# A change to a kernel

A Trainium2 kernel in raw Bass. Each change is traced through the code before it is run; then its result is given, and at the end why.

## The inputs

From the reference program:

~~~python
D_MODEL = 1024
BATCH = 1
SEQ = 512
DEPTH = 1
HEAD_DIM = 64
ATTN_GROUPS = ((128, 1), (512, 4), (2048, 16))
HEADS_PER_GROUP = 4
N_ATTN_HEADS = HEADS_PER_GROUP * len(ATTN_GROUPS)
ATTN_WIDTH = N_ATTN_HEADS * HEAD_DIM
ATTN_OUT_WIDTH = HEADS_PER_GROUP * HEAD_DIM
CONV_WIDTH = D_MODEL
CONV_K = 3
N_BUCKETS = 32
MAX_DISTANCE = 2048
N_EXPERTS = 32
TOP_K = 4
D_EXPERT = D_MODEL
SWIGLU_LIMIT = 7.0
SWIGLU_ALPHA = 1.702
MOE_BLOCK = 128
EPS = 1e-6
IN_SPLITS = (CONV_WIDTH, CONV_WIDTH, CONV_WIDTH, ATTN_WIDTH, ATTN_WIDTH, ATTN_WIDTH, D_MODEL, D_MODEL)
IN_WIDTH = sum(IN_SPLITS)
IN_CUTS = tuple(int(c) for c in np.cumsum(IN_SPLITS)[:-1])
kernel_name = "hybrid_gated_conv_dilated_attn_moe"
_drawn_inputs = setup_inputs
def setup_inputs(seed: int = 0) -> dict:
    key = jax.random.key(seed)
    ks = jax.random.split(key, 20)
    f32 = jnp.float32
    nrm = lambda k, shape, scale: jax.random.normal(k, shape, f32) * scale
    return {
        "x": nrm(ks[0], (BATCH, SEQ, D_MODEL), 1.0),
        "norm1_g": 1.0 + nrm(ks[1], (DEPTH, D_MODEL), 0.01),
        "w_in": nrm(ks[2], (DEPTH, D_MODEL, IN_WIDTH), D_MODEL ** -0.5),
        "q_norm_g": 1.0 + nrm(ks[3], (DEPTH, HEAD_DIM), 0.01),
        "k_norm_g": 1.0 + nrm(ks[4], (DEPTH, HEAD_DIM), 0.01),
        "rel_bias": nrm(ks[5], (N_BUCKETS, N_ATTN_HEADS), 0.1),
        "conv_w": nrm(ks[6], (DEPTH, CONV_K, CONV_WIDTH), CONV_K ** -0.5),
        "w_branch_conv": nrm(ks[7], (DEPTH, CONV_WIDTH, D_MODEL), CONV_WIDTH ** -0.5),
        "w_branch_attn": nrm(ks[8], (DEPTH, ATTN_OUT_WIDTH, D_MODEL), ATTN_OUT_WIDTH ** -0.5),
        "w_out": nrm(ks[9], (DEPTH, D_MODEL, D_MODEL), D_MODEL ** -0.5),
        "norm2_g": 1.0 + nrm(ks[10], (DEPTH, D_MODEL), 0.01),
        "w_router": nrm(ks[11], (DEPTH, D_MODEL, N_EXPERTS), D_MODEL ** -0.5),
        "b_router": nrm(ks[12], (DEPTH, N_EXPERTS), 0.01),
        "w_gate_up": nrm(ks[13], (DEPTH, N_EXPERTS, D_MODEL, 2 * D_EXPERT), D_MODEL ** -0.5),
        "b_gate_up": nrm(ks[14], (DEPTH, N_EXPERTS, 2 * D_EXPERT), 0.01),
        "w_down": nrm(ks[15], (DEPTH, N_EXPERTS, D_EXPERT, D_MODEL), D_EXPERT ** -0.5),
        "b_down": nrm(ks[16], (DEPTH, N_EXPERTS, D_MODEL), 0.01),
    }
def setup_inputs(seed=0):
    import zlib
    import numpy as np
    out = dict(_drawn_inputs(seed))
    spreads = {}
    factors = {'q_norm_g': 6.342, 'k_norm_g': 8.0, 'rel_bias': 2.986, 'b_gate_up': 8.0, 'b_down': 8.0}
    for name, (base, spread) in spreads.items():
        noise = np.random.default_rng([zlib.crc32(name.encode()), seed]).standard_normal(out[name].shape)
        drawn = base * np.exp(spread * noise) if base else spread * noise
        out[name] = __import__('jax').numpy.asarray(drawn.astype(out[name].dtype))
    for name, factor in factors.items():
        out[name] = (out[name] * factor).astype(out[name].dtype)
    return out
~~~

## The kernel

This version passes the check below. Parts that the changes do not touch are left out, as marked.

~~~python
import math
from contextlib import ExitStack
import numpy as np
import concourse.bass as bass
from concourse import mybir
F32 = mybir.dt.float32
F32R = mybir.dt.float32r
BF16 = mybir.dt.bfloat16
U32 = mybir.dt.uint32
ALU = mybir.AluOpType
ACT = mybir.ActivationFunctionType
AX = mybir.AxisListType
P = 128
D = 1024
S = 512
NB = S // P
# ... lines 17 to 23 left out
NE = 32
TOPK = 4
# ... lines 26 to 34 left out
MAXOVER = S * TOPK // (P + 1)
MAXBLK = NE + MAXOVER
NCOL = MAXBLK + 1
OUT_OF_RANGE = 1 << 14
RAW = 3
UN = 4
XRAW, XUN = 6, 8
CH = 2048
# ... lines 43 to 51 stand in the diff
    c[:, C_ID:C_ID + P] = np.eye(P)
    c[:, C_TRI:C_TRI + P] = p[:, None] < p[None, :]
    c[:, C_BLK:C_BLK + P] = (p[:, None] // DH == p[None, :] // DH) / DH
    c[:, C_ONE:C_ONE + P] = 1.0
    c[:, C_IOTA:C_IOTA + P] = p[None, :] + 1
# ... lines 57 to 65 stand in the diff
    d = np.maximum(dist.astype(np.float32), np.float32(1.0))
    large = exact + (np.log(d / np.float32(exact)) / np.float32(math.log(MAXDIST / exact))
                     * np.float32(BUCKETS - exact)).astype(np.int32)
    return np.where(dist < exact, dist, np.minimum(large, BUCKETS - 1))
def bucket_rows():
# ... lines 71 to 79 left out
    return rows.reshape(BUCKETS + 1, -1)
# ... lines 81 to 93 left out
CPE = 12
# ... lines 95 to 130 left out
    for kind, n in STEPS:
# ... lines 132 to 148 left out
EV = {(kind, i): n for n, (kind, i, _, _) in enumerate(EVENTS)}
FREED = []
for _kind, _i, _bank, _eng in EVENTS:
    FREED.append((_eng, 1 + sum(e == _eng for e, _ in FREED)))
# ... lines 153 to 156 left out
BEFORE = []
for _n, _e in enumerate(EVENTS):
    BEFORE.append(max((m for m in range(_n) if EVENTS[m][2] == _e[2]), default=None))
def hybrid_block(nc, x, norm1_g, w_in, q_norm_g, k_norm_g, rel_bias, conv_w, w_branch_conv,
# ... lines 161 to 163 left out
    with ctx:
        def sb(name, shape, dt=F32):
            return ctx.enter_context(nc.sbuf_tensor(name, shape, dt))
        def sem(name):
            return ctx.enter_context(nc.semaphore(name))
# ... lines 169 to 175 stand in the diff
        w_lo = sb("w_lo", [P, UN, UH], F32R)
        zT = sb("zT", [P, 2, KD, S], F32R)
        oT = sb("oT", [P, 2, 2, S], F32R)
        r1 = sb("r1", [P, 4 * D])
        r2 = sb("r2", [P, 6 * D])
        r3 = sb("r3", [P, 9 * 512])
        work = sb("work", [P, 4 * D])
# ... lines 183 to 189 stand in the diff
        ublk = sb("ublk", [P, NCOL + 2], U32)
        with nc.sbuf_tensor("hT", [P, 2, KD, S], F32R) as hT:
            pass
        more_raw = sb("more_raw", [P, XRAW - RAW, CH])
        xT = sb("xT", [P, 2 * KD, P], F32R)
        ident = cst[:, C_ID:C_ID + P]
        ones = cst[:, C_ONE:C_ONE + P]
# ... lines 197 to 200 left out
        xs = r1[:, 0:D]
        ysb = r1[:, D:2 * D]
        bdn = r1[0:NE, 2 * D:3 * D]
        gT = r1[0:NE, 3 * D:3 * D + S]
        qk = r2[:, :].rearrange("p (j s) -> p j s", j=2 * QT)
        ya = r2[:, 0:4 * D].rearrange("p (k s) -> p k s", k=KD)
        x2 = r2[:, 0:4 * D].rearrange("p (b d) -> p b d", b=NB)
# ... lines 208 to 212 left out
        ohk = tail[:, 0:512].rearrange("p (b k e) -> p b k e", b=NB, k=TOPK)
        msk = tail[:, 512:640].rearrange("p (b e) -> p b e", b=NB)
        k4 = tail[:, 640:768].rearrange("p (b e) -> p b e", b=NB)
        gmat = tail[:, 768:896].rearrange("p (b e) -> p b e", b=NB)
# ... lines 217 to 224 left out
        gate = tail[:, 1824:1840].rearrange("p (b k) -> p b k", b=NB)
# ... lines 226 to 255 left out
        bk_A, bk_B, bk_D, bk_T = 0, 2, 4, 6
# ... lines 257 to 296 left out
        top4_ok, gate_exp_ok, chosen_ok, ranks_pe = [sem(n) for n in ("top4_ok", "gate_exp_ok", "chosen_ok", "ranks_pe")]
        blocks_ok, offsets_pe, tables_ok, over_ok = [sem(n) for n in ("blocks_ok", "offsets_pe", "tables_ok", "over_ok")]
        down_bias_in, gates_ok, gT_pe, gT_ok, down_bias_pe, x2_biased = [
            sem(n) for n in ("down_bias_in", "gates_ok", "gT_pe", "gT_ok", "down_bias_pe", "x2_biased")]
# ... lines 301 to 311 left out
        act_ok = sem("act_ok")
        y_ok = sem("y_ok")
        y_out = sem("y_out")
# ... lines 315 to 324 stand in the diff
            return 4 * g + (1 + which)
        def hi_tile(g, which):
            return 4 * g + which
        def unit_base(g):
            return UF if isinstance(g, int) and g == 0 else UPE * g + (UF - 8)
        w_in_v = w_in[0].rearrange("(k p) n -> p k n", p=P)
        w_bc_v = w_branch_conv[0].rearrange("(k p) n -> p k n", p=P)
# ... lines 332 to 340 stand in the diff
            if name == "wba":
                return w_ba_v
            if name == "wbc":
# ... lines 344 to 347 left out
        def raw_unit(n, slot):
            half = raw[:, slot, UH * (n % 2):UH * (n % 2) + UH]
            if n < UF and CHUNKS[n // 2][0] == "wba":
                return raw[:, slot, :].rearrange("p (k n) -> p k n", k=2)[:, :, 512 * (n % 2):512 * (n % 2) + 512]
            return half
        def expert_raw(g, c):
            q = c if isinstance(g, int) and g == 0 else c - 4
            slot = (q + RAW) % XRAW
            nth = (CPE // XRAW) * g + (q // XRAW + 1)
            return (raw[:, slot, :] if slot < RAW else more_raw[:, slot - RAW, :]), slot, nth
# ... lines 358 to 373 left out
        def _(sp):
            sp.dma_start(bk_sb, buckets).then_inc(bk_in, 16)
            sp.dma_start(relm[0:BUCKETS, :], rel_bias).then_inc(bk_in, 16)
            sp.dma_start(cst[:, :], consts).then_inc(c_in, 16)
            for b in range(NB):
                sp.dma_start(xin[:, b, :], x_v[:, b, :]).then_inc(x_in[b], 16)
            sp.wait_ge(records_ok, 1)
            sp.dma_start(slot_dram.rearrange("(p c) i -> p c i", p=P), slots[:, 2:NCOL + 2, :]).then_inc(slots_set, 16)
# ... lines 382 to 401 left out
            for c in range(RAW, NF):
# ... lines 403 to 407 left out
                if CHUNKS[c] == ("wo", 3):
                    sp.wait_ge(merged_ok, KD)
                    for b in range(NB):
                        sp.dma_start(x2[:, b, :], x_v[:, b, :]).then_inc(x2_in, 16)
                    sp.dma_start(g2b, bass.AP(
                        norm2_g.tensor, norm2_g.offset, [[0, P], [1, D]])).then_inc(g2_in, 16)
                    sp.dma_start(wr_sb, w_router[0].rearrange("(k p) e -> p k e", p=P)).then_inc(wr_in, 16)
                    sp.dma_start(br_sb, bass.AP(b_router.tensor, b_router.offset, [[0, P], [1, NE]])).then_inc(wr_in, 16)
# ... lines 416 to 444 left out
            sp.dma_start(bdn, b_down[0]).then_inc(down_bias_in, 16)
# ... lines 446 to 450 left out
            nblk = sp.value_load(ublk[0:1, NCOL:NCOL + 1], min_val=NE, max_val=MAXBLK)
            with sp.If(nblk > NE):
                with sp.Fori(NE, nblk) as g:
                    e = sp.value_load(ublk[0:1, bass.ds(g, 1)], min_val=0, max_val=NE - 1)
                    before = sp.value_load(ublk[0:1, bass.ds(g - 1, 1)], min_val=0, max_val=NE - 1)
                    for c in range(CPE):
                        load_expert(g, c, e if c < 8 else before)
# ... lines 458 to 474 stand in the diff
                before = BEFORE[ev]
                if before is not None:
                    eng, n = FREED[before]
# ... lines 478 to 491 left out
            pe.transpose(ps[:, 7, 0:34 + KD], stage, ident[0:34 + KD, 0:34 + KD]).then_inc(pe_small, 1)
# ... lines 493 to 640 left out
            pe.matmul(ps[:, 3, NE:2 * NE], nb_all, ident[0:NE, 0:NE], start=False, stop=True).then_inc(offsets_pe, 1)
# ... lines 642 to 655 left out
            nblk = pe.value_load(ublk[0:1, NCOL:NCOL + 1], min_val=NE, max_val=MAXBLK)
            def gate_up(g, j):
# ... lines 658 to 661 left out
                if k == 0:
                    for s in range(2):
                        pe.matmul(ps[:, base + s, :], sel[:, bass.ds(g, 1), :],
                                  bpart[:, D * s + 512 * half:D * s + 512 * half + 512],
# ... lines 666 to 671 left out
            def down(g, pos, k):
                wh, wl = expert_unit(0, pos), expert_unit(1, pos)
                pe.wait_ge(split_lo, unit_base(g) + (pos + 1))
                for s in range(2):
                    c = slice(512 * s, 512 * s + 512)
                    last = three(ps[:, bk_D + s, :], aTh[:, k, :], aTl[:, k, :], wh[:, c], wl[:, c],
                                 k == 0, k == KD - 1)
                last.then_inc(used, 1)
            def next_rows(g, half):
                if half == 0:
                    pe.wait_ge(xs_in, 16 * g + 32)
# ... lines 683 to 690 stand in the diff
                pe.wait_ge(turned_read, tile(g, BEGIN))
                for j in range(16):
                    if j == 8:
# ... lines 694 to 701 left out
                pe.wait_ge(y_ok, 2 * g)
# ... lines 703 to 709 left out
            pe.wait_ge(turned_read, tile(nblk, BEGIN))
            pe.wait_ge(act_ok, 2 * nblk)
            turn_act(0)
            pe.wait_ge(act_ok, 2 * nblk + 1)
            turn_act(1)
            pe.wait_ge(y_ok, 2 * nblk)
# ... lines 716 to 734 stand in the diff
                sc.wait_ge(rawin[(n // 2) % RAW], 16 * (n // 2 // RAW + 1))
                if n >= UN:
                    sc.wait_ge(used, n - UN + 1)
                nc.scalar.activation(packed(w_hi, n), raw_unit(n, (n // 2) % RAW), ACT.Copy).then_inc(split_hi, 1)
            sc.wait_ge(eps_ok, 1)
            nc.scalar.activation(stat[:, 30:31], stat[:, 31:32], ACT.Sqrt)
            for b in range(NB):
# ... lines 742 to 744 left out
                nc.scalar.activation(work[:, 0:D] if b % 2 == 0 else work[:, D:2 * D], xin[:, b, :], ACT.Square,
                                     accum_out=stat[:, b:b + 1]).then_inc(ssq, 1)
            sc.wait_ge(ssq, NB)
            nc.scalar.activation(stat[:, 4:8], stat[:, 0:4], ACT.Sqrt, scale=1.0 / D,
                                 bias=stat[:, 31:32]).then_inc(rstd_s, 1)
            for j in range(5):
                w = min(512, (NSH + 2) * VEC - 512 * j)
                sc.wait_ge(pe_vec, j + 1)
                nc.scalar.activation(vec_sb[:, 512 * j:512 * j + w], ps[0:NH, j, 0:w], ACT.Copy).then_inc(vec_rd, 1)
# ... lines 754 to 756 left out
            for k in range(KD):
                sc.wait_ge(done, DONE[("xT", k)])
                nc.scalar.activation(hT[:, 0, k, :], ps[:, k, :], ACT.Copy, scale=small[:, k:k + 1]).then_inc(hi_ok, 1)
            for kind, n in STEPS:
                if kind == "unit":
# ... lines 762 to 764 left out
                    if name == "wba":
                        for m in range(4):
# ... lines 767 to 770 left out
                            nc.scalar.activation(ya[:, 4 * (n % 2) + m, :], ps[:, EVENTS[ev][2], :],
                                                 ACT.Copy).then_inc(freed["act"], 1)
# ... lines 773 to 776 left out
                    if name == "wo":
                        for b in range(NB):
# ... lines 779 to 783 left out
                            nc.scalar.activation(work[:, 0:256], x2[:, b, 256 * i:256 * i + 256], ACT.Square,
                                                 accum_out=stat[:, 32 + NB * b + i:33 + NB * b + i]).then_inc(ssq, 1)
                        continue
                    for m in range(2):
# ... lines 788 to 796 left out
                        if name == "cc":
# ... lines 798 to 803 left out
                            nc.scalar.activation(cu[:, m, :], ps[:, EVENTS[ev][2], :],
                                                 ACT.Copy).then_inc(freed["act"], 1)
                        if name == "cb":
                            sc.wait_ge(freed["dve"], FREED[EV[(name, t)]][1])
                            nc.scalar.activation(zT[:, 0, t, :], yv[:, m, :], ACT.Copy).then_inc(z_hi, 1)
# ... lines 809 to 821 left out
                        if name == "ga":
                            sc.wait_ge(merged_ok, t + 1)
                            nc.scalar.activation(zT[:, 0, t, :], cu[:, m, :], ACT.Copy).then_inc(merged_hi, 1)
                elif kind == "ss":
# ... lines 826 to 830 left out
                    nc.scalar.activation(cu[:, n % 2, :], ps[:, EVENTS[ev][2], :], ACT.Sqrt,
                                         bias=stat[:, 31:32]).then_inc(freed["act"], 1)
                elif kind == "M":
                    sc.wait_ge(negmax_ok, n + 1)
                    nc.scalar.activation(prob, prob, ACT.Exp, bias=stat[:, 8:9],
                                         accum_out=stat[:, 9:10]).then_inc(exp_ok, 1)
                    sc.wait_ge(recip_ok, n + 1)
                    nc.scalar.activation(prob, prob, ACT.Copy, scale=stat[:, 11:12]).then_inc(probs_ok, 1)
                elif kind == "T":
                    sc.wait_ge(probsT_pe, n + 1)
                    nc.scalar.activation(pT[:, 0:512], ps[:, 6, :], ACT.Copy).then_inc(probsT_a, 1)
                elif kind == "PV":
# ... lines 843 to 845 left out
                    nc.scalar.activation(oT[half, 0, hh // 2, P * b:P * b + P][:, ::-1], ps[half, 7, 256:256 + P],
                                         ACT.Copy).then_inc(oT_hi, 1)
            def split_expert(g, pos):
                chunk, slot, nth = expert_raw(g, pos // 2)
                sc.wait_ge(xraw_in[slot], 16 * nth)
                sc.wait_ge(used, unit_base(g) + (pos - XUN + 1))
                nc.scalar.activation(expert_unit(0, pos), chunk[:, UH * (pos % 2):UH * (pos % 2) + UH],
                                     ACT.Copy).then_inc(split_hi, 1)
            sc.wait_ge(sum_ok, 1)
            nc.scalar.activation(stat[:, 16:20], stat[:, 12:16], ACT.Sqrt, scale=1.0 / D,
                                 bias=stat[:, 31:32]).then_inc(rstd_s, 1)
            for k in range(0, KD, 2):
                sc.wait_ge(h2T_pe, k + 1)
                nc.scalar.activation(h2T[:, k, :], ps[:, k, :], ACT.Copy,
                                     scale=small[:, 34 + k:35 + k]).then_inc(h2T_a, 1)
# ... lines 861 to 864 left out
            nc.scalar.activation(lgT, ps[0:NE, 0, :], ACT.Copy).then_inc(logitsT_ok, 1)
            sc.wait_ge(top4_ok, 1)
            nc.scalar.activation(gate, gate, ACT.Exp).then_inc(gate_exp_ok, 1)
            for j in range(6, XUN):
                split_expert(0, j)
            for half in range(2):
                sc.wait_ge(turned_pe, 2 + half)
                nc.scalar.activation(xTh[:, 4 * half:4 * half + 4, :],
                                     ps[:, bk_T + half, :].rearrange("p (k n) -> p k n", n=P),
                                     ACT.Copy).then_inc(turned_hi, 1)
            sc.wait_ge(blocks_ok, 2)
            nblk = sc.value_load(ublk[0:1, NCOL:NCOL + 1], min_val=NE, max_val=MAXBLK)
            def turned(g, which, dst, bank):
                sc.wait_ge(turned_pe, tile(g, which))
                nc.scalar.activation(dst, ps[:, bank, :].rearrange("p (k n) -> p k n", n=P),
                                     ACT.Copy).then_inc(turned_hi, 1)
            def sigmoid(g, half):
                sc.wait_ge(gate_clamped, 2 * g + half + 1)
                nc.scalar.activation(sgb, g1b, ACT.Sigmoid, scale=ALPHA).then_inc(sigmoid_ok, 1)
# ... lines 884 to 892 stand in the diff
                    sigmoid(0, 0)
            turned(0, ROWS0, xTh[:, 0:4, :], bk_T)
            turned(0, ROWS1, xTh[:, 4:8, :], bk_T + 1)
            sigmoid(0, 1)
            with sc.Fori(1, nblk) as g:
                for j in range(UPE):
# ... lines 899 to 901 left out
                    if j == 5:
                        turned(g, ACT0, aTh[:, 0:4, :], bk_T)
                    if j == 7:
                        turned(g, ACT1, aTh[:, 4:8, :], bk_T + 1)
# ... lines 906 to 909 left out
                    if j == 21:
                        turned(g, ROWS0, xTh[:, 0:4, :], bk_T)
                turned(g, ROWS1, xTh[:, 4:8, :], bk_T + 1)
            for pos in range(8):
                split_expert(nblk, pos)
                if pos == 1:
                    turned(nblk, ACT0, aTh[:, 0:4, :], bk_T)
                    turned(nblk, ACT1, aTh[:, 4:8, :], bk_T + 1)
                    store_y(nblk, unit_base(nblk), nblk)
            store_y(nblk, unit_base(nblk) + 8, nblk + 1)
        @block.vector
        def _(ve):
            links = [0]
            def link(ins):
                links[0] += 1
                ins.then_inc(chain, 1)
                ve.wait_ge(chain, links[0])
            def split(n):
                ve.wait_ge(split_hi, n + 1)
                nc.vector.tensor_tensor(packed(w_lo, n), raw_unit(n, (n // 2) % RAW), packed(w_hi, n).bitcast(F32),
# ... lines 930 to 940 stand in the diff
            ve.wait_ge(rstd_s, 1)
            link(nc.vector.reciprocal(stat[:, 4:8], stat[:, 4:8]))
            for b in range(NB):
                nc.vector.tensor_scalar(xin[:, b, :], xin[:, b, :], stat[:, 4 + b:5 + b], None,
                                        ALU.mult).then_inc(xn_ok, 1)
# ... lines 946 to 948 left out
            for k in range(KD):
                ve.wait_ge(hi_ok, k + 1)
                nc.vector.scalar_tensor_tensor(hT[:, 1, k, :], ps[:, k, :], small[:, k:k + 1],
                                               hT[:, 0, k, :].bitcast(F32), ALU.mult,
                                               ALU.subtract).then_inc(freed["dve"], 1)
            def convolve(m, t):
                u, y = cu[:, m, :], yv[:, m, :]
                tap = [small[:, 8 + KD * i + t:9 + KD * i + t] for i in range(3)]
                link(nc.vector.tensor_scalar(y, u, tap[2], None, ALU.mult))
                def add(dst, src, w):
                    link(nc.vector.scalar_tensor_tensor(dst, src, w, dst, ALU.mult, ALU.add))
                add(y[:, P:S], u[:, 0:S - P], tap[1])
# ... lines 961 to 963 left out
                nc.vector.scalar_tensor_tensor(y2[:, 0:2, 1:P], u2[:, 2:4, 0:P - 1], tap[0], y2[:, 0:2, 1:P],
                                               ALU.mult, ALU.add).then_inc(conv_ok, 1)
            for kind, n in STEPS:
                if kind == "unit":
# ... lines 968 to 974 left out
                    if name in ("v", "wo"):
                        for b in range(NB):
# ... lines 977 to 981 left out
                            else:
# ... lines 983 to 986 left out
                                nc.vector.tensor_tensor(dst, src, dst, ALU.add).then_inc(freed["dve"], 1)
                        continue
                    for m in range(2):
                        t = 2 * i + m
                        if name == "cx":
# ... lines 992 to 994 left out
                            nc.vector.tensor_tensor(cu[:, m, :], cu[:, m, :], ps[:, EVENTS[ev][2], :],
                                                    ALU.mult).then_inc(freed["dve"], 1)
# ... lines 997 to 1001 left out
                        if name == "cb":
# ... lines 1003 to 1005 left out
                            nc.vector.tensor_tensor(yv[:, m, :], yv[:, m, :], ps[:, EVENTS[ev][2], :],
                                                    ALU.mult).then_inc(freed["dve"], 1)
# ... lines 1008 to 1010 left out
                        if name == "wbc":
# ... lines 1012 to 1016 left out
                            nc.vector.tensor_tensor(t1[:, t, :], cu[:, m, :], ps[:, EVENTS[ev][2], :],
                                                    ALU.mult).then_inc(freed["dve"], 1)
                        if name == "ga":
                            ve.wait_ge(freed["act"], FREED[EV[("ga", t)]][1])
                            link(nc.vector.tensor_tensor(cu[:, m, :], cu[:, m, :], ya[:, t, :], ALU.mult))
                            nc.vector.tensor_tensor(cu[:, m, :], cu[:, m, :], t1[:, t, :], ALU.add).then_inc(merged_ok, 1)
# ... lines 1023 to 1025 left out
                elif kind == "ss":
# ... lines 1027 to 1037 left out
                    nc.vector.scalar_tensor_tensor(dst, a, g, b, ALU.mult, ALU.mult).then_inc(freed["dve"], 1)
                elif kind == "M":
# ... lines 1040 to 1049 left out
                    nc.vector.tensor_reduce(stat[:, 10:11], prob, AX.X, ALU.max).then_inc(logits_ok, 1)
                    ve.wait_ge(logits_ok, n + 1)
                    nc.vector.tensor_scalar(stat[:, 8:9], stat[:, 10:11], -1.0, None, ALU.mult).then_inc(negmax_ok, 1)
                    ve.wait_ge(exp_ok, n + 1)
                    nc.vector.reciprocal(stat[:, 11:12], stat[:, 9:10]).then_inc(recip_ok, 1)
# ... lines 1055 to 1070 left out
            nc.vector.tensor_reduce(stat[:, 12:16], stat[:, 32:32 + 4 * NB].rearrange("p (b i) -> p b i", b=NB),
                                    AX.X, ALU.add).then_inc(sum_ok, 1)
            def half_turned(k):
                ve.wait_ge(h2T_pe, k + 1)
                nc.vector.tensor_scalar(h2T[:, k, :], ps[:, k, :], small[:, 34 + k:35 + k], None,
                                        ALU.mult).then_inc(h2T_d, 1)
            half_turned(1)
            ve.wait_ge(rstd_s, 2)
            nc.vector.reciprocal(stat[:, 16:20], stat[:, 16:20]).then_inc(rstd2_ok, 1)
# ... lines 1080 to 1083 left out
            for b in range(NB):
                nc.vector.scalar_tensor_tensor(h2[:, b, :], x2[:, b, :], stat[:, 16 + b:17 + b], g2b,
                                               ALU.mult, ALU.mult).then_inc(h2_ok, 1)
# ... lines 1087 to 1089 left out
            for b in range(NB):
                last = nc.vector.scalar_tensor_tensor(lgt[:, b, :], ps[:, 1, NE * b:NE * b + NE],
                                                      stat[:, 16 + b:17 + b], br_sb, ALU.mult, ALU.add)
# ... lines 1093 to 1096 left out
            link(nc.vector.tensor_scalar(idxf[:, :, 0:TOPK], idx8[:, :, 0:TOPK], 1.0, None, ALU.add))
            for b in range(NB):
                nc.vector.tensor_tensor(ohk[:, b], idxf[:, b, 0:TOPK].unsqueeze(2).to_broadcast([P, TOPK, NE]),
                                        cst[:, C_IOTA:C_IOTA + NE].unsqueeze(1).to_broadcast([P, TOPK, NE]),
                                        ALU.is_equal)
            nc.vector.tensor_tensor(gate, top8[:, :, 0:TOPK], top8[:, :, 0:1].to_broadcast([P, NB, TOPK]),
                                    ALU.subtract).then_inc(top4_ok, 1)
            ve.wait_ge(top4_ok, 1)
            nc.vector.tensor_reduce(msk, ohk.rearrange("p b k e -> p b e k"), AX.X, ALU.add).then_inc(chosen_ok, 1)
            ve.wait_ge(ranks_pe, 1)
# ... lines 1107 to 1112 stand in the diff
                                                   off32.unsqueeze(1).to_broadcast([P, TOPK, NE]), ALU.mult)
                link(last)
                link(nc.vector.tensor_reduce(o16, byoff.rearrange("p b k e -> p (b k) e"), AX.X, ALU.add))
                e16 = idxf[:, :, 0:TOPK]
# ... lines 1117 to 1121 left out
                link(nc.vector.scalar_tensor_tensor(o16, o16, float(NE + 1), q16[:, 0, :], ALU.add, ALU.mult))
                link(nc.vector.tensor_tensor(o16v, o16v, e16, ALU.add))
                link(nc.vector.tensor_tensor(q16[:, 1, :], q16[:, 1, :], q16[:, 2, :], ALU.add))
                link(nc.vector.tensor_tensor(o16, o16, q16[:, 1, :], ALU.add))
                link(nc.vector.tensor_tensor(q16[:, 1, :], q16[:, 1, :], q16[:, 0, :], ALU.add))
                link(nc.vector.scalar_tensor_tensor(r16, q16[:, 1, :], -float(P), r16, ALU.mult, ALU.add))
                link(nc.vector.scalar_tensor_tensor(o16, r16, float(NCOL), o16, ALU.mult, ALU.add))
                nc.vector.tensor_scalar(record_at[:, :], o16, -float(NCOL + 1), None, ALU.add).then_inc(places_ok, 1)
            for b in range(NB):
                nc.vector.tensor_scalar(hot[:, b, :], cst[:, C_IOTA:C_IOTA + P], sg1[:, b, 0:1], None,
                                        ALU.is_equal).then_inc(hot_ok, 1)
            for b in range(NB):
                last = nc.vector.tensor_tensor(byexp[:, b], ohk[:, b],
                                               sg1[:, b, :].unsqueeze(1).to_broadcast([P, TOPK, NE]), ALU.mult)
            link(last)
            link(nc.vector.tensor_reduce(r16, byexp.rearrange("p b k e -> p (b k) e"), AX.X, ALU.add))
# ... lines 1138 to 1141 left out
            link(nc.vector.tensor_tensor(nbk[:, 0:1], nbk[:, 0:1], nbk[:, 1:2], ALU.add))
            nc.vector.tensor_tensor(nbk[:, 3:4], nbk[:, 0:1], nbk[:, 2:3], ALU.add).then_inc(blocks_ok, 1)
            ve.wait_ge(turned_pe, 1)
            ve.wait_ge(ix_set, 1)
            nc.vector.tensor_scalar(uix[:, 0:1], ps[:, bk_T, 0:1], float(OUT_OF_RANGE), None,
                                    ALU.add).then_inc(turned_read, 1)
# ... lines 1148 to 1150 left out
            nc.vector.tensor_copy(off32, ps[:, 3, 0:NE])
            link(nc.vector.tensor_copy(inc32, ps[:, 3, NE:2 * NE]))
            nc.vector.tensor_scalar(ublk[:, NCOL + 1:NCOL + 2], ps[:, 3, 2 * NE - 1:2 * NE], float(NE - 1), None,
                                    ALU.add)
# ... lines 1155 to 1160 stand in the diff
                ve.wait_ge(turned_hi, half + 1)
                dst = xTl[:, 4 * half:4 * half + 4, :]
                nc.vector.tensor_tensor(dst, ps[:, bk_T + half, :].rearrange("p (k n) -> p k n", n=P),
                                        xTh[:, 4 * half:4 * half + 4, :].bitcast(F32),
                                        ALU.subtract).then_inc(turned_read, 1)
            ve.wait_ge(blocks_ok, 2)
            nblk = ve.value_load(ublk[0:1, NCOL:NCOL + 1], min_val=NE, max_val=MAXBLK)
            def activate(g, half):
                bank = bk_A + 2 * half
                ve.wait_ge(used, unit_base(g) + (8 * half + 8))
                nc.vector.tensor_scalar(g1b, ps[:, bank, :], LIMIT, None, ALU.min).then_inc(gate_clamped, 1)
                nc.vector.tensor_scalar(u1b, ps[:, bank + 1, :], LIMIT, -LIMIT, ALU.min,
                                        ALU.max).then_inc(up_clamped, 1)
                ve.wait_ge(up_clamped, 2 * g + (half + 1))
                nc.vector.scalar_tensor_tensor(u1b, u1b, 1.0, g1b, ALU.add, ALU.mult).then_inc(gate_up_ok, 1)
# ... lines 1176 to 1178 left out
                nc.vector.tensor_tensor(act[:, half, :], u1b, sgb, ALU.mult).then_inc(act_ok, 1)
            def turned(g, which, hi, lo, bank):
                ve.wait_ge(turned_hi, hi_tile(g, which))
# ... lines 1182 to 1204 stand in the diff
            with ve.Fori(1, nblk) as g:
                for j in range(UPE):
                    split_expert(g, j)
                    if j == 5:
                        turned(g, ACT0, aTh[:, 0:4, :], aTl[:, 0:4, :], bk_T)
                    if j == 7:
                        turned(g, ACT1, aTh[:, 4:8, :], aTl[:, 4:8, :], bk_T + 1)
# ... lines 1212 to 1215 left out
                    if j == 21:
                        turned(g, ROWS0, xTh[:, 0:4, :], xTl[:, 0:4, :], bk_T)
                turned(g, ROWS1, xTh[:, 4:8, :], xTl[:, 4:8, :], bk_T + 1)
            for pos in range(8):
                split_expert(nblk, pos)
# ... lines 1221 to 1244 stand in the diff
            def link(ins):
                links[0] += 1
# ... lines 1247 to 1252 stand in the diff
            link(nc.gpsimd.tensor_tensor(braw, braw, bpart, ALU.subtract))
            link(nc.gpsimd.tensor_copy(btmp, braw))
            link(nc.gpsimd.tensor_copy(bpart[NE:2 * NE, :], btmp[NE:2 * NE, :]))
            link(nc.gpsimd.tensor_tensor(braw, braw, btmp, ALU.subtract))
            nc.gpsimd.tensor_copy(bpart[2 * NE:3 * NE, :], braw[2 * NE:3 * NE, :]).then_inc(bias_parts_ok, 1)
            gp.wait_ge(bias_parts_ok, 1)
            link(nc.gpsimd.tensor_scalar(
                sel[:, 0:NE, :], cst[0:3 * NE, C_IOTA:C_IOTA + NE].unsqueeze(2).to_broadcast([3 * NE, NE, P]),
                cst[0:3 * NE, C_RMOD:C_RMOD + 1], None, ALU.is_equal))
# ... lines 1262 to 1268 stand in the diff
                    in_offset=bass.IndirectOffsetOnAxis(ap=uix[:, 0:1], axis=0),
                    bounds_check=last_token, oob_is_err=False).then_inc(xs_in, 16)
            gp.wait_ge(xs_set, 1)
# ... lines 1272 to 1278 stand in the diff
                    out=slot_dram, out_offset=bass.IndirectOffsetOnAxis(ap=record_at[:, n:n + 1], axis=0),
                    in_=rec[:, n, :], in_offset=None).then_inc(slots_out, 16)
            gp.wait_ge(slots_out, 16 * NREC)
            gp.dma_start(slots[:, 2:NCOL + 2, :], slot_dram.rearrange("(p c) i -> p c i", p=P)).then_inc(slots_in, 16)
            jrow = cst[:, C_IOTA:C_IOTA + MAXOVER].unsqueeze(2).to_broadcast([P, MAXOVER, NE])
            erow = cst[:, C_IOTA:C_IOTA + NE].unsqueeze(1).to_broadcast([P, MAXOVER, NE])
            off_b = off32.unsqueeze(1).to_broadcast([P, MAXOVER, NE])
            inc_b = inc32.unsqueeze(1).to_broadcast([P, MAXOVER, NE])
            over = slice(NE, MAXBLK)
            def total(dst, src):
                w = NE
                while w > 2:
                    w //= 2
                    link(nc.gpsimd.tensor_tensor(src[:, :, 0:w], src[:, :, 0:w], src[:, :, w:2 * w], ALU.add))
                link(nc.gpsimd.tensor_tensor(dst, src[:, :, 0], src[:, :, 1], ALU.add))
            def over_experts():
# ... lines 1295 to 1298 left out
                link(nc.gpsimd.tensor_tensor(ov1, ov1, ov2, ALU.mult))
                link(nc.gpsimd.tensor_tensor(ov2, ov1, erow, ALU.mult))
                link(nc.gpsimd.tensor_copy(eb[:, 0:NE], cst[:, C_IOTA:C_IOTA + NE]))
                link(nc.gpsimd.memset(eb[:, MAXBLK:NCOL], 1.0))
                total(eb[:, over], ov2)
            def over_selectors():
                link(nc.gpsimd.tensor_scalar(sel[:, over, :], eb[0:3 * NE, over].unsqueeze(2).to_broadcast(
                    [3 * NE, MAXOVER, P]), cst[0:3 * NE, C_RMOD:C_RMOD + 1], None, ALU.is_equal))
                link(nc.gpsimd.tensor_scalar(eb, eb, 1.0, -1.0, ALU.max, ALU.add))
                nc.gpsimd.tensor_copy(ublk[:, 0:NCOL], eb).then_inc(over_ok, 1)
                gp.wait_ge(over_ok, 1)
            gp.wait_ge(blocks_ok, 2)
            nblk = gp.value_load(ublk[0:1, NCOL:NCOL + 1], min_val=NE, max_val=MAXBLK)
            but_one = gp.value_load(ublk[0:1, NCOL + 1:NCOL + 2], min_val=NE - 1, max_val=MAXBLK - 1)
            def gather_next(g):
                gp.wait_ge(turned_pe, FIRST_ROWS if isinstance(g, int) and g == 0 else tile(g, BEGIN))
                nc.gpsimd.tensor_copy(uix[:, 0:1], slots[:, bass.ds(g + 3, 1), 0]).then_inc(column_ok, 1)
# ... lines 1316 to 1345 stand in the diff
    import concourse.bacc as bacc
    from concourse.bass_utils import run_bass_kernel_spmd
    nc = bacc.Bacc("TRN2", target_bir_lowering=False, num_devices=1)
    arrays, args = {}, []
    given = {name: np.ascontiguousarray(inputs[name]) for name in INS}
    given["consts"] = constants()
    given["buckets"] = bucket_rows()
# ... lines 1353 to 1359 stand in the diff
~~~

## The check

Each version is built for the chip and then run in the instruction-level simulator with its race detector on. The run must end, and the outputs must be finite and agree with the reference within bounds. A version can fail by a data race, a semaphore race, a deadlock, NaN or inf, wrong values, a read of memory that it has not written, or a refusal by the build. The simulator fills memory that was never written with NaN and refuses most reads of bytes that still belong to an earlier tile.

## Change 1, to the kernel above

~~~diff
--- before.py
+++ after.py
@@ -43,9 +43,9 @@
 UH = CH // 2
 AHEAD = 3
 C_ID, C_TRI, C_BLK, C_ONE, C_IOTA = 0, 128, 256, 384, 512
-C_TOK, C_RMOD, C_REC = 640, 644, 646
+C_TOK, C_RMOD, C_SPARE, C_REC = 640, 644, 645, 646
 NREC = NB * TOPK
-C_END = C_REC + 2 * NREC
+C_END = C_REC + NREC
 def constants():
     c = np.zeros((P, C_END), np.float32)
     p = np.arange(P)
@@ -57,9 +57,9 @@
     for b in range(NB):
         c[:, C_TOK + b] = NB * p + b - OUT_OF_RANGE
         for k in range(TOPK):
-            c[:, C_REC + 2 * (TOPK * b + k)] = NB * p + b
-            c[:, C_REC + 2 * (TOPK * b + k) + 1] = TOPK * (NB * p + b) + k
+            c[:, C_REC + TOPK * b + k] = NB * p + b
     c[:, C_RMOD] = p % NE + 1
+    c[:, C_SPARE] = S + p
     return c
 def bucket(dist):
     exact = BUCKETS // 2
@@ -169,7 +169,6 @@
         vec_dram = nc.dram_tensor("toeplitz_vectors", (NH, (NSH + 2) * VEC), F32, kind="Internal").ap()
         h2_dram = nc.dram_tensor("expert_inputs", (S, D), F32, kind="Internal").ap()
         slot_dram = nc.dram_tensor("slot_records", (P * NCOL, 2), U32, kind="Internal").ap()
-        y_dram = nc.dram_tensor("expert_outputs", (S * TOPK, D), F32, kind="Internal").ap()
         ps = ctx.enter_context(nc.psum_tensor("ps", [P, 8, 512], F32))
         raw = sb("raw", [P, RAW, CH])
         w_hi = sb("w_hi", [P, UN, UH], F32R)
@@ -183,7 +182,7 @@
         cst = sb("cst", [P, C_END])
         small = sb("small", [P, 34 + KD])
         stat = sb("stat", [P, 32 + 4 * NB])
-        uix = sb("uix", [P, 2], U32)
+        uix = sb("uix", [P, 3], U32)
         rec = sb("rec", [P, NREC, 2], U32)
         record_at = sb("record_at", [P, NREC], U32)
         slots = sb("slots", [P, NCOL + 2, 2], U32)
@@ -315,10 +314,8 @@
         slots_set, slots_out, slots_in = sem("slots_set"), sem("slots_out"), sem("slots_in")
         places_ok, records_ok = sem("places_ok"), sem("records_ok")
         row_column_ok = sem("row_column_ok")
-        combined = sem("combined")
+        out_set = sem("out_set")
         rows_free = sem("rows_free")
-        final_in = [sem(f"final_in{n}") for n in range(2 * NB)]
-        out_stored = sem("out_stored")
         BEGIN, ACT0, ACT1, ROWS0, ROWS1 = range(5)
         FIRST_ROWS = 3
         def tile(g, which):
@@ -332,9 +329,8 @@
         w_ba_v = w_branch_attn[0].rearrange("(k p) n -> p k n", p=P)
         w_out_v = w_out[0].rearrange("(k p) n -> p k n", p=P)
         x_v = x[0].rearrange("(i b) d -> i b d", b=NB)
-        out_v = out[0].rearrange("(i b) d -> i b d", b=NB)
+        out_v = out[0:S].rearrange("(i b) d -> i b d", b=NB)
         h2_v = h2_dram.rearrange("(i b) d -> i b d", b=NB)
-        y_v = y_dram.rearrange("(i b k) d -> i b k d", b=NB, k=TOPK)
         def front_source(c):
             name, i = CHUNKS[c]
             cols = slice(256 * i, 256 * i + 256)
@@ -458,17 +454,6 @@
             last_e = sp.value_load(ublk[0:1, bass.ds(nblk - 1, 1)], min_val=0, max_val=NE - 1)
             for c in range(4):
                 load_expert(nblk, c, last_e, what=8 + c)
-            sp.wait_ge(y_out, 16 * nblk)
-            places = [raw[:, 0:2, :].rearrange("p a n -> p (a n)"),
-                      more_raw[:, 0:2, :].rearrange("p a n -> p (a n)"), work[:, :], r3[:, 0:4 * D]]
-            for b in range(NB):
-                for k in range(0, TOPK, 2):
-                    sp.dma_start(places[b][:, D * k:D * k + 2 * D].rearrange("p (k d) -> p k d", k=2),
-                                 y_v[:, b, k:k + 2]).then_inc(final_in[2 * b + k // 2], 16)
-            for b in range(NB):
-                sp.wait_ge(combined, TOPK * b + TOPK)
-                sp.dma_start(out_v[:, b, :], x2[:, b, :]).then_inc(out_stored, 16)
-            sp.wait_ge(out_stored, 16 * NB)
         @block.tensor
         def _(pe):
             def bank_free(ev):
@@ -683,8 +668,30 @@
                     pe.wait_ge(turned_read, FIRST_ROWS if isinstance(g, int) and g == 0 else tile(g, ACT1))
                 turn_rows(half)
             pe.wait_ge(turned_read, FIRST_ROWS)
+            def down_bias(b):
+                bank = bk_D if b % 2 == 0 else bk_T
+                for n in range(2):
+                    last = pe.matmul(ps[:, bank + n, :], gT[:, P * b:P * b + P],
+                                     bdn[:, 512 * n:512 * n + 512], start=True, stop=True)
+                last.then_inc(down_bias_pe, 1)
             for j in range(16):
                 gate_up(0, j)
+                if j == 3:
+                    pe.wait_ge(gates_ok, 1)
+                    for b in range(NB):
+                        last = pe.transpose(ps[0:NE, bk_D, P * b:P * b + P], gmat[:, b, :], ident)
+                    last.then_inc(gT_pe, 1)
+                if j == 6:
+                    pe.wait_ge(gT_ok, 1)
+                    pe.wait_ge(down_bias_in, 16)
+                    down_bias(0)
+                    down_bias(1)
+                if j == 9:
+                    pe.wait_ge(x2_biased, 1)
+                    down_bias(2)
+                    pe.wait_ge(x2_biased, 2)
+                    down_bias(3)
+            pe.wait_ge(x2_biased, NB)
             next_rows(0, 0)
             next_rows(0, 1)
             with pe.Fori(1, nblk) as g:
@@ -716,19 +723,6 @@
             pe.wait_ge(turned_read, tile(nblk, ACT1))
             for k in range(KD):
                 down(nblk, k, k)
-            pe.wait_ge(gates_ok, 1)
-            for b in range(NB):
-                last = pe.transpose(ps[0:NE, 0, P * b:P * b + P], gmat[:, b, :], ident)
-            last.then_inc(gT_pe, 1)
-            pe.wait_ge(gT_ok, 1)
-            pe.wait_ge(down_bias_in, 16)
-            for b in range(NB):
-                if b >= 2:
-                    pe.wait_ge(x2_biased, b - 1)
-                for n in range(2):
-                    last = pe.matmul(ps[:, 2 * (b % 2) + n, :], gT[:, P * b:P * b + P],
-                                     bdn[:, 512 * n:512 * n + 512], start=True, stop=True)
-                last.then_inc(down_bias_pe, 1)
         @block.scalar
         def _(sc):
             def split(n):
@@ -884,9 +878,10 @@
             def store_y(g, units, stored):
                 sc.wait_ge(used, units)
                 sc.wait_ge(rows_free, stored)
+                sc.wait_ge(row_column_ok, stored)
                 for s in range(2):
                     nc.scalar.activation(ysb[:, 512 * s:512 * s + 512], ps[:, bk_D + s, :],
-                                         ACT.Copy).then_inc(y_ok, 1)
+                                         ACT.Copy, scale=uix[:, 2:3].bitcast(F32)).then_inc(y_ok, 1)
             for j in range(XUN, 16):
                 split_expert(0, j)
                 if j == 12:
@@ -930,11 +925,12 @@
                                         ALU.subtract).then_inc(split_lo, 1)
             nc.vector.memset(stat[:, 31:32], EPS).then_inc(eps_ok, 1)
             nc.vector.memset(uix[:, :], 0).then_inc(ix_set, 1)
-            nc.vector.memset(slots[:, :, :], OUT_OF_RANGE).then_inc(records_ok, 1)
+            nc.vector.memset(slots[:, :, 1], 0)
             nc.vector.memset(relm[BUCKETS:BUCKETS + 1, :], 1.0).then_inc(relset, 1)
             ve.wait_ge(c_in, 16)
-            nc.vector.tensor_copy(rec[:, :, :].rearrange("p n i -> p (n i)"),
-                                  cst[:, C_REC:C_END]).then_inc(records_ok, 1)
+            nc.vector.tensor_copy(slots[:, :, 0], cst[:, C_SPARE:C_SPARE + 1].to_broadcast([P, NCOL + 2])
+                                  ).then_inc(records_ok, 1)
+            nc.vector.tensor_copy(rec[:, :, 0], cst[:, C_REC:C_END]).then_inc(records_ok, 1)
             ve.wait_ge(pe_small, 1)
             link(nc.vector.tensor_copy(small[:, :], ps[:, 7, 0:34 + KD]))
             nc.vector.tensor_scalar(small[:, 32:33], small[:, 32:33], DH ** -0.5, None, ALU.mult).then_inc(small_rd, 1)
@@ -1107,6 +1103,20 @@
             ve.wait_ge(chosen_ok, 1)
             link(nc.vector.scalar_tensor_tensor(sg1, ps[:, 1, 0:P].rearrange("p (b e) -> p b e", b=NB), 1.0, msk,
                                                 ALU.add, ALU.mult))
+            def gates():
+                ve.wait_ge(gate_exp_ok, 1)
+                link(nc.vector.tensor_reduce(stat[:, 20:24], gate, AX.X, ALU.add))
+                link(nc.vector.reciprocal(stat[:, 20:24], stat[:, 20:24]))
+                link(nc.vector.tensor_tensor(gate, gate, stat[:, 20:24].unsqueeze(2).to_broadcast([P, NB, TOPK]),
+                                             ALU.mult))
+                nc.vector.tensor_copy(rec[:, :, 1].bitcast(F32).rearrange("p (b k) -> p b k", b=NB),
+                                      gate).then_inc(records_ok, 1)
+            def gates_by_expert():
+                for b in range(NB):
+                    last = nc.vector.tensor_tensor(ohk[:, b], ohk[:, b],
+                                                   gate[:, b, :].unsqueeze(2).to_broadcast([P, TOPK, NE]), ALU.mult)
+                link(last)
+                nc.vector.tensor_reduce(gmat, ohk.rearrange("p b k e -> p b e k"), AX.X, ALU.add).then_inc(gates_ok, 1)
             def place_records():
                 for b in range(NB):
                     last = nc.vector.tensor_tensor(byoff[:, b], ohk[:, b],
@@ -1155,6 +1165,7 @@
             nc.vector.tensor_scalar(ublk[:, NCOL:NCOL + 1], ps[:, 3, 2 * NE - 1:2 * NE], float(NE), None,
                                     ALU.add).then_inc(blocks_ok, 1)
             place_records()
+            gates()
             for j in range(4, 6):
                 split_expert(0, j)
             for half in range(2):
@@ -1182,23 +1193,26 @@
                 nc.vector.tensor_tensor(lo, ps[:, bank, :].rearrange("p (k n) -> p k n", n=P), hi.bitcast(F32),
                                         ALU.subtract).then_inc(turned_read, 1)
             ve.sem_inc(act_ok, 1)
-            def gates():
-                ve.wait_ge(gate_exp_ok, 1)
-                link(nc.vector.tensor_reduce(stat[:, 20:24], gate, AX.X, ALU.add))
-                link(nc.vector.reciprocal(stat[:, 20:24], stat[:, 20:24]))
-                link(nc.vector.tensor_tensor(gate, gate, stat[:, 20:24].unsqueeze(2).to_broadcast([P, NB, TOPK]),
-                                             ALU.mult))
-                for b in range(NB):
-                    last = nc.vector.tensor_tensor(ohk[:, b], ohk[:, b],
-                                                   gate[:, b, :].unsqueeze(2).to_broadcast([P, TOPK, NE]), ALU.mult)
-                link(last)
-                nc.vector.tensor_reduce(gmat, ohk.rearrange("p b k e -> p b e k"), AX.X, ALU.add).then_inc(gates_ok, 1)
+            def add_down_bias(b):
+                bank = bk_D if b % 2 == 0 else bk_T
+                ve.wait_ge(down_bias_pe, b + 1)
+                nc.vector.tensor_tensor(x2[:, b, :], x2[:, b, :],
+                                        ps[:, bank:bank + 2, :].rearrange("p a n -> p (a n)"),
+                                        ALU.add).then_inc(x2_biased, 1)
             for j in range(6, 16):
                 split_expert(0, j)
                 if j == 6:
-                    gates()
+                    gates_by_expert()
+                if j == 9:
+                    ve.wait_ge(gT_pe, 1)
+                    nc.vector.tensor_copy(gT, ps[0:NE, bk_D, :]).then_inc(gT_ok, 1)
                 if j == 12:
                     activate(0, 0)
+                    add_down_bias(0)
+                    add_down_bias(1)
+                if j == 14:
+                    add_down_bias(2)
+                    add_down_bias(3)
             turned(0, ROWS0, xTh[:, 0:4, :], xTl[:, 0:4, :], bk_T)
             turned(0, ROWS1, xTh[:, 4:8, :], xTl[:, 4:8, :], bk_T + 1)
             activate(0, 1)
@@ -1221,24 +1235,6 @@
                 if pos == 1:
                     turned(nblk, ACT0, aTh[:, 0:4, :], aTl[:, 0:4, :], bk_T)
                     turned(nblk, ACT1, aTh[:, 4:8, :], aTl[:, 4:8, :], bk_T + 1)
-            ve.wait_ge(gT_pe, 1)
-            nc.vector.tensor_copy(gT, ps[0:NE, 0, :]).then_inc(gT_ok, 1)
-            for b in range(NB):
-                ve.wait_ge(down_bias_pe, b + 1)
-                nc.vector.tensor_tensor(x2[:, b, :], x2[:, b, :],
-                                        ps[:, 2 * (b % 2):2 * (b % 2) + 2, :].rearrange("p a n -> p (a n)"),
-                                        ALU.add).then_inc(x2_biased, 1)
-            ve.wait_ge(x2_biased, NB)
-            places = [raw[:, 0:2, :].rearrange("p a n -> p (a n)"),
-                      more_raw[:, 0:2, :].rearrange("p a n -> p (a n)"), work[:, :], r3[:, 0:4 * D]]
-            for b in range(NB):
-                for k in range(TOPK):
-                    if k % 2 == 0:
-                        ve.wait_ge(final_in[2 * b + k // 2], 16)
-                    nc.vector.scalar_tensor_tensor(x2[:, b, :], places[b][:, D * k:D * k + D], gate[:, b, k:k + 1],
-                                                   x2[:, b, :], ALU.mult, ALU.add).then_inc(combined, 1)
-                    if k + 1 < TOPK:
-                        ve.wait_ge(combined, TOPK * b + k + 1)
         @block.gpsimd
         def _(gp):
             links = [0]
@@ -1247,6 +1243,7 @@
                 ins.then_inc(pchain, 1)
                 gp.wait_ge(pchain, links[0])
             gp.sem_inc(rows_free, 2)
+            gp.sem_inc(row_column_ok, 1)
             gp.wait_ge(bias_in, 16 * 3)
             gp.wait_ge(c_in, 16)
             link(nc.gpsimd.tensor_copy(bpart, braw))
@@ -1262,7 +1259,7 @@
             gp.wait_ge(h2_out, 16 * NB)
             gp.wait_ge(h2T_pe, KD)
             nc.gpsimd.memset(xs, 0.0).then_inc(xs_set, 1)
-            last_token, last_row = gp.to_reg(S - 1), gp.to_reg(S * TOPK - 1)
+            last_token = gp.to_reg(S - 1)
             def gather():
                 nc.gpsimd.indirect_dma_start(
                     out=xs, out_offset=None, in_=h2_dram,
@@ -1272,7 +1269,7 @@
             gp.wait_ge(turned_read, 1)
             gather()
             gp.wait_ge(places_ok, 1)
-            gp.wait_ge(records_ok, 2)
+            gp.wait_ge(records_ok, 3)
             gp.wait_ge(slots_set, 16)
             for n in range(NREC):
                 nc.gpsimd.indirect_dma_start(
@@ -1316,30 +1313,37 @@
                 gp.wait_ge(column_ok, g + 1)
                 gp.sem_inc(gp_step, 1)
                 gather()
-            def scatter(g, nth, outputs):
-                nc.gpsimd.tensor_copy(uix[:, 1:2], slots[:, bass.ds(g, 1), 1]).then_inc(row_column_ok, 1)
+            def scatter(g, outputs):
+                nc.gpsimd.tensor_copy(uix[:, 1:3], slots[:, bass.ds(g, 1), :].rearrange("p o i -> p (o i)")
+                                      ).then_inc(row_column_ok, 1)
                 gp.wait_ge(y_ok, outputs)
-                gp.wait_ge(row_column_ok, nth)
+                gp.wait_ge(row_column_ok, g)
                 gp.sem_inc(gp_step, 1)
                 nc.gpsimd.indirect_dma_start(
-                    out=y_dram, out_offset=bass.IndirectOffsetOnAxis(ap=uix[:, 1:2], axis=0),
-                    in_=ysb, in_offset=None, bounds_check=last_row, oob_is_err=False).then_inc(y_out, 16)
+                    out=out, out_offset=bass.IndirectOffsetOnAxis(ap=uix[:, 1:2], axis=0),
+                    in_=ysb, in_offset=None, compute_op=ALU.add).then_inc(y_out, 16)
             def stored(blocks):
                 gp.wait_ge(y_out, 16 * blocks)
                 gp.sem_inc(rows_free, 1)
             gp.wait_ge(slots_in, 16)
             gather_next(0)
             over_experts()
+            gp.wait_ge(x2_biased, NB)
+            for b in range(NB):
+                gp.dma_start(out_v[:, b, :], x2[:, b, :]).then_inc(out_set, 16)
+            gp.dma_start(out[S:S + P, :], x2[:, 0, :]).then_inc(out_set, 16)
             gather_next(1)
             over_selectors()
+            gp.wait_ge(out_set, 16 * (NB + 1))
             with gp.Fori(1, but_one) as before:
                 g = before + 1
-                scatter(g, before, 2 * before + 2)
+                scatter(g, 2 * before + 2)
                 gather_next(g)
                 stored(before)
-            scatter(nblk, but_one, 2 * nblk)
+            scatter(nblk, 2 * nblk)
             stored(but_one)
-            scatter(nblk + 1, nblk, 2 * nblk + 2)
+            scatter(nblk + 1, 2 * nblk + 2)
+            gp.wait_ge(y_out, 16 * nblk)
 INS = ["x", "norm1_g", "w_in", "q_norm_g", "k_norm_g", "rel_bias", "conv_w", "w_branch_conv", "w_branch_attn",
        "w_out", "norm2_g", "w_router", "b_router", "w_gate_up", "b_gate_up", "w_down", "b_down"]
 def kernel(**inputs):
@@ -1353,7 +1357,7 @@
     for name, a in given.items():
         arrays[f"in_{name}"] = a
         args.append(nc.dram_tensor(f"in_{name}", a.shape, mybir.dt.from_np(a.dtype), kind="ExternalInput").ap())
-    args.append(nc.dram_tensor("out", (1, S, D), F32, kind="ExternalOutput").ap())
+    args.append(nc.dram_tensor("out", (S + P, D), F32, kind="ExternalOutput").ap())
     hybrid_block(nc, *args)
     r = run_bass_kernel_spmd(nc, [arrays], core_ids=[0])
-    return r.results[0]["out"]
+    return r.results[0]["out"][0:S].reshape(1, S, D)
~~~

### Trace

1. Hunks in order.
 - Constants: `C_REC` now holds NREC=16 token words, and `C_SPARE` holds `S + p`.
 - `y_dram` goes, and `uix` grows to [P,3].
 - `combined`, `final_in` and `out_stored` go; `out_set` comes. `out_v` is taken over `out[0:S]`, and `y_v` goes.
 - SP loses its final loads and stores.
 - PE: the gate transpose and the down-bias matmuls move into block 0 (banks 4,5 and 6,7), and the tail copy is removed.
 - Scalar: `store_y` also waits `row_column_ok` and scales by `uix[:, 2:3]`.
 - Vector: new `slots`/`rec` initialisation, a third `records_ok`, `gates()` early, `gates_by_expert`, `gT` copy at j=9, bias adds at j=12 and 14. The final combine is removed.
 - Pool: `row_column_ok` starts at 1. `scatter` copies `uix[:, 1:3]` and accumulates into `out`, which x2 initialises under `out_set`.
 - Host: output is (S+P, D), sliced on return.

2. Records. `rec[:, :, 0]` gets `NB * p + b`, which matches row NB*i+b of `out_v`. `slots[:, :, 0]` gets 512+p and `slots[:, :, 1]` gets 0, so both words of every slot are written, columns 0 and 1 included. SP waits `records_ok` 1, which is raised by the copy issued after the unsignalled memset. The Trainium skill calls VectorE's queue strict FIFO, and the copy is later on it. Pool waits 3, raised by `gates()` after its `rec[:, :, 1]` write. The copy sits after `ve.wait_ge(c_in, 16)`, and SP issued the constants before blocking on `records_ok`, so no cycle forms.

3. Do padding rows do harm? The gather has `bounds_check=last_token` (511), so 512+p is skipped and xs keeps finite data. The gate word is 0, so the row contributes 0. The accumulate goes to row 512+p, distinct per partition, and within one expert's block each token is named once. The skill warns that repeated indices in one accumulating scatter lose additions; no index repeats here.

4. Are accumulates ordered against each other and against the initial data? Pool issues five stores of x2 after `x2_biased` NB and waits `out_set` 80 before the loop. Scatter g=2 is followed by `stored(1)`, which waits y_out 16 before scatter 3. In the middle, g=10 is followed by a wait for 144, exactly nine scatters. At the end, `scatter(nblk)` is followed by 16*(nblk-1), then `scatter(nblk + 1)`, then 16*nblk. Each read-modify-write of `out` is complete before the next starts.

5. Does the copy keep the gate bits? The U32 pair goes through Pool `tensor_copy`. If it passed through fp32, a pattern near 2^30 would lose about six low mantissa bits, a relative change near 1e-5. That is harmless either way. The scale operand is [P,1] fp32 in SBUF, legal for an activation.

6. Can PE stall in block 0?
 - After gate_up(0,3) it waits `gates_ok`, raised by vector at j=6; splits up to 7 need no new PE unit.
 - After gate_up(0,6) it waits `gT_ok`, raised after vector split 9. Scalar split 9 needs used UF+2, already given.
 - After gate_up(0,9) it waits `x2_biased` 1, from vector j=12. `activate(0, 0)` needs UF+8, and scalar split 12 needs UF+5, while UF+10 is available.
 - Vector j=14 needs UF+7, then `down_bias_pe` 3 and 4, which PE issues at x2_biased 1 and 2.
 No cycle is visible. The raw-slot waits in `load_expert` are left out.

7. PSUM. Bank 4 holds the transpose; vector copies it, and `gT_ok` precedes down_bias(0). Banks 6,7 are free after `turned_read` FIRST_ROWS. down_bias(2) waits for add 1, down_bias(3) for add 2. Row transposes into 6,7 wait `x2_biased` NB. Each reuse has its wait. Whether `gT`'s bytes in r1 are shared with something live in block 0 stands in lines left out.

8. Counts of `row_column_ok`. Initially 1; scatter(2) makes 2 and waits 2; scatter(nblk+1) makes nblk+1. `store_y(..., stored)` waits rows_free and row_column_ok at `stored`. The last two calls use nblk and nblk+1. The values agree, and scatter g's copy never depends on store g, so there is no deadlock.

9. Is the new column of `uix` safe against its new reader? Steady state: store g reads `uix[:, 2:3]`, written by scatter g's copy. The next write is scatter g+1's, behind `stored(g-1)`, so behind y_out of scatter g, which waited y_ok 2g, i.e. store g. That is ordered for g≥2.

10. The first trip. rows_free starts at 2, scatter(2) waits `2 * before + 2` = 4, and PE waits `y_ok, 2 * g` = 2 before the first down. So a store runs in iteration 1 with stored=1, before any down result exists. Its call is in lines left out, but these counts require it. It waits `row_column_ok` ≥ 1, met by the initial `sem_inc`, then reads `uix[:, 2:3]` twice. The first writer from Pool is scatter(2)'s `tensor_copy(uix[:, 1:3], ...)`, issued before `gp.wait_ge(y_ok, outputs)`. Which waits precede that copy? Among others, `x2_biased` NB (vector, j=14), `turned_pe` 5 (PE, rows of block 1), `column_ok`, `over_ok` and `out_set` 80. None of them comes from the iteration-1 store. PE reaches turned_pe 5 in `next_rows(0, 1)`, before iteration 1 begins.

11. The other direction: could scalar have waited for the copy? It needs only 1, not 2. So the Pool write and the scalar read of the same four bytes per partition are unordered both ways. The value does not matter, since that store's rows are overwritten by store 2 before any scatter. The previous version had no scalar read of `uix`, and its copy touched only column 1, so this pair is new.

12. Weighing. The arithmetic, counts, accumulate order and PSUM reuse hold as far as printed. The one open pair is store 1's read of `uix[:, 2:3]` against scatter(2)'s copy. A detector that works by ordering should report it; one that needs real overlap may miss it, and then the outputs would be right. The forecast is a data race on `uix`.

Verdict before the run: it fails with a data race (chance of passing: 36 in 100).

### Result

The version failed with a data race.

~~~text
RaceCondition: Single-core race (core 0)
WRITE(uix) without proper synchronization with prior op READ(uix) which is Activation instruction #283, but this WRITE is only synchronized with Activation instructions through #274.
Prior Instruction I-4872 : ACT Activation out=[dt.float32@r1_set+1536:[[4096, 128], [1, 512]]] in=[dt.float32@ps_set+2560:[[4096, 128], [1, 512]], 0, dt.float32@uix_set+2:[[3, 128], [1, 1]], 0] func=ActivationFunctionType.Copy  update:S[y_ok]++1
Current Instruction I-6365 :  PL TensorCopy out=[dt.uint32@uix_set+1:[[3, 128], [1, 2]]] in=[dt.uint32@slots_set:R[Pool_tmp_6372][[100, 128], [1, 2]]]  update:S[row_column_ok]++1
~~~

## Trying a fix

Step 11, building on step 10, found it: I-4872, Activation #283, is the second half (`r1_set+1536`) of store 1, reading `uix_set+2`. I-6365 is `scatter`'s copy, synchronized only through #274. The copy must wait for the previous store's two `y_ok` increments.

~~~diff
--- before.py
+++ after.py
@@ -1315,4 +1315,5 @@
                 gather()
             def scatter(g, outputs):
+                gp.wait_ge(y_ok, outputs - 2)
                 nc.gpsimd.tensor_copy(uix[:, 1:3], slots[:, bass.ds(g, 1), :].rearrange("p o i -> p (o i)")
                                       ).then_inc(row_column_ok, 1)
~~~

Before scatter 2 copies, `y_ok` must be 2, so both reads of store 1 are complete; every later copy likewise follows store g-1. Store 1 needs only the initial `row_column_ok` increment, and the same scatter already waits for `y_ok` 4 afterwards, so no cycle appears. Scalar raises its counts in order, so later increments are safe. What remains is a fault hidden later, in the accumulating stores or the first trip's left-out lines. Chance of passing: 83 in 100.

The patched version ran through, but was refused by a rule of the check.

~~~text
negative_wait: it waits on a semaphore against a negative constant, or a register that may be negative, for which a chip waits for ever: leave such a wait out: ['Pool_tmp_6412']
~~~

### A second try, on top of the first

The patched version ran through, so the race on `uix` no longer stopped it; the wait was right in place, but its form fell short. The message now names a register, `Pool_tmp_6412`, that a Pool wait uses and that the check holds may be negative. The first try added one expression to Pool's waits, `outputs - 2`. Its real values are never negative: `2 * before` with `before` from 1, then `2 * nblk - 2` and `2 * nblk` with `nblk` at least `NE`. The likely reason is that the check does not prove this for a register formed by subtraction. The same counts exist without one: the block before `g` is `before` in the loop, `but_one` for `nblk`, and `nblk` for `nblk + 1`. Multiples of `before`, `but_one` and `nblk` already stand in waits such as `stored`, which were not named.

~~~diff
--- before.py
+++ after.py
@@ -1314,6 +1314,6 @@
                 gp.sem_inc(gp_step, 1)
                 gather()
-            def scatter(g, outputs):
-                gp.wait_ge(y_ok, outputs - 2)
+            def scatter(g, previous, outputs):
+                gp.wait_ge(y_ok, 2 * previous)
                 nc.gpsimd.tensor_copy(uix[:, 1:3], slots[:, bass.ds(g, 1), :].rearrange("p o i -> p (o i)")
                                       ).then_inc(row_column_ok, 1)
@@ -1339,10 +1339,10 @@
             with gp.Fori(1, but_one) as before:
                 g = before + 1
-                scatter(g, 2 * before + 2)
+                scatter(g, before, 2 * before + 2)
                 gather_next(g)
                 stored(before)
-            scatter(nblk, 2 * nblk)
+            scatter(nblk, but_one, 2 * nblk)
             stored(but_one)
-            scatter(nblk + 1, 2 * nblk + 2)
+            scatter(nblk + 1, nblk, 2 * nblk + 2)
             gp.wait_ge(y_out, 16 * nblk)
 INS = ["x", "norm1_g", "w_in", "q_norm_g", "k_norm_g", "rel_bias", "conv_w", "w_branch_conv", "w_branch_attn",
~~~

The three waits keep the values of the first try, 2(g-1), so each copy still follows both reads of store g-1 and no cycle is added. No wait now subtracts; `but_one` is loaded with minimum `NE - 1` and equals `nblk - 1`. The earlier run ended, so a hidden race is unlikely. The remaining risk is that the named register came from another wait, or that the refusal came before the outputs were compared. Chance of passing: 88 in 100.

The patched version passed the check.

The run confirms that writing the waits without a subtraction satisfies the check; which call's `outputs - 2` was refused is not shown. The patched version, not run on a chip, cures the race. By the code the new wait adds order at scatter 2 alone, giving up only that copy's chance to precede store 1. "No wait now subtracts" is too wide: `split_expert` still waits for `unit_base(g) + (pos - XUN + 1)`.

## Why change 1 failed

The rule is in the first message: a Pool write of `uix` needs a wait that orders it after an earlier Activation read. Before the change, `store_y` did not read `uix` and the copy wrote column 1 only, so nothing had to order the two.

The second message gives a rule of its own: a wait's count must not be a register that may be negative. That fault came with the first try, not with change 1.

On a chip the accesses are equally unordered, but store 1's rows are overwritten by store 2 before scatter 2, which waits `y_ok` 4. By the code the outputs would be unharmed (not run).

The trace in hindsight. The forecast of a data race on `uix` was right, and steps 10 and 11 decided it. Recounted, `y_out` 144 for nine scatters at g=10, `turned_pe` 5, and the `uix` ordering from g≥2 in step 9 hold.

Step 10 inferred the loop's store call from counts because its lines are left out; the message agrees with it. Step 6 left the `load_expert` waits open and step 7 left `gT`'s bytes in `r1` open; the patched version keeps both arrangements and passed in the simulator. Step 12's doubt whether the detector would report the pair is settled: it did.

To carry over. When a pipelined store gains a read of a small buffer that another engine refills, check the priming trip separately: a pre-incremented semaphore lets the reader start without making the first refill wait for that read, even where the steady-state waits order every later trip.
